# A change to a kernel

A Trainium2 kernel in Tile for eight cores. Each change is traced through the code before it is run; then its result is given, and at the end why.

## The inputs

From the reference program:

~~~python
D_MODEL = 2048
BATCH = 1
SEQ = 512
DEPTH = 1
GRID_W = 64
CTX_LEN = 256
HG_HEADS = 8
HG_DK = 128
HG_DV = 128
HG_WIDTH = HG_HEADS * HG_DV
HG_CHUNK = 32
ATT_HEADS = 8
ATT_KV_HEADS = 2
HEAD_DIM = 128
ATT_WIDTH = ATT_HEADS * HEAD_DIM
WINDOW = 128
ATT_BLOCK = 128
ROPE_THETA = 10000.0
D_MIX = HG_WIDTH + ATT_WIDTH
HG_COLS = 3 * HG_HEADS * HG_DK + 2 * HG_HEADS * HG_DV
ATT_COLS = (ATT_HEADS + 2 * ATT_KV_HEADS) * HEAD_DIM
IN_COLS = HG_COLS + ATT_COLS
D_FF = ((8 * D_MODEL + 3 * 256 - 1) // (3 * 256)) * 256
N_MOD = 6
RMS_EPS = 1e-6
NEG_INF = -1e30
LB_SLACK = 1.0
kernel_name = "hymba_style_hgrn2_window_gqa_dit_block"
_drawn_inputs = setup_float32
def setup_float32(seed: int = 0) -> dict:
    key = jax.random.key(0)
    ks = jax.random.split(key, 17)
    nrm = lambda k, shape, s: s * jax.random.normal(k, shape, jnp.float32)
    hg_lb = nrm(ks[9], (DEPTH + 1, 2, HG_HEADS * HG_DK), 0.1).at[DEPTH].add(LB_SLACK)
    return {
        "x": nrm(ks[0], (BATCH, SEQ, D_MODEL), 1.0),
        "c": nrm(ks[1], (BATCH, D_MODEL), 1.0),
        "ctx": nrm(ks[2], (BATCH, CTX_LEN, D_MODEL), 1.0),
        "c_ctx": nrm(ks[3], (D_MODEL,), 1.0),
        "w_mod": nrm(ks[4], (DEPTH, D_MODEL, N_MOD * D_MODEL), 0.5 * D_MODEL ** -0.5),
        "b_mod": nrm(ks[5], (DEPTH, N_MOD * D_MODEL), 0.01),
        "norm_mix_g": 1.0 + nrm(ks[6], (DEPTH, D_MODEL), 0.05),
        "norm_ffn_g": 1.0 + nrm(ks[7], (DEPTH, D_MODEL), 0.05),
        "w_in": nrm(ks[8], (DEPTH, D_MODEL, IN_COLS), D_MODEL ** -0.5),
        "hg_lb": hg_lb,
        "hg_norm_g": 1.0 + nrm(ks[10], (DEPTH, HG_DV), 0.05),
        "q_norm_g": 1.0 + nrm(ks[11], (DEPTH, HEAD_DIM), 0.05),
        "k_norm_g": 1.0 + nrm(ks[12], (DEPTH, HEAD_DIM), 0.05),
        "attn_sink": nrm(ks[13], (DEPTH, ATT_HEADS), 1.0),
        "w_out": nrm(ks[14], (DEPTH, D_MIX, D_MODEL), D_MIX ** -0.5),
        "w_gate_up": nrm(ks[15], (DEPTH, D_MODEL, 2 * D_FF), D_MODEL ** -0.5),
        "w_down": nrm(ks[16], (DEPTH, D_FF, D_MODEL), D_FF ** -0.5),
    }
def setup_float32(seed=0):
    import zlib
    import numpy as np
    out = dict(_drawn_inputs(seed))
    spreads = {}
    factors = {'ctx': 4.188,
     'b_mod': 5.477,
     'norm_mix_g': 5.85,
     'norm_ffn_g': 3.647,
     'hg_norm_g': 6.611,
     'q_norm_g': 8.0,
     'k_norm_g': 8.0,
     'attn_sink': 8.0}
    for name, (base, spread) in spreads.items():
        noise = np.random.default_rng([zlib.crc32(name.encode()), seed]).standard_normal(out[name].shape)
        drawn = base * np.exp(spread * noise) if base else spread * noise
        out[name] = __import__('jax').numpy.asarray(drawn.astype(out[name].dtype))
    for name, factor in factors.items():
        out[name] = (out[name] * factor).astype(out[name].dtype)
    return out
def setup_inputs():
    return {k: jnp.asarray(v).astype(jnp.bfloat16) for k, v in setup_float32(0).items()}
~~~

## The kernel

This version passes the check below.

~~~python
import numpy as np
import concourse.bass as bass
from concourse import mybir
BF = mybir.dt.bfloat16
F32 = mybir.dt.float32
U8 = mybir.dt.uint8
ALU = mybir.AluOpType
ACTF = mybir.ActivationFunctionType
AX = mybir.AxisListType.X
ALL = [list(range(8))]
EPS = 1e-6
def input_shard_spec():
    a = ("core_a", "core_b", "hbm")
    return {
        "ctx": (None, a, None),
        "hg_lb": (None, None, a),
        "attn_sink": (None, a),
        "w_out": (None, None, a),
        "w_down": (None, None, a),
    }
def _rope_table():
    p = np.arange(128)
    inv = 10000.0 ** (-np.arange(32, dtype=np.float64) / 32)
    row = np.stack([2 * n + p // 64 for n in range(4)], 1)[:, :, None] * inv
    col = (p % 64)[:, None] * inv
    parts = [np.cos(row), np.sin(row), -np.sin(row)]
    cparts = [np.cos(col), np.sin(col), -np.sin(col)]
    t = np.concatenate([a.reshape(128, 128) for a in parts] + cparts, 1)
    return np.ascontiguousarray(t.astype(np.float32))
def _ropek_table():
    inv = 10000.0 ** (-np.arange(32, dtype=np.float64) / 32)
    out = np.zeros((8, 96, 2, 2, 2, 32))
    out[:, :, 0] = 1.0
    for r in range(8):
        for p in range(64):
            for b, pos in enumerate((r, p)):
                out[r, p, 0, b, :, :] = np.cos(pos * inv)
                out[r, p, 1, b, 0] = -np.sin(pos * inv)
                out[r, p, 1, b, 1] = np.sin(pos * inv)
    return np.ascontiguousarray(out.reshape(768, 256).astype(np.float32))
def _consts():
    i = np.arange(128)
    s, t = i[:, None], i[None, :]
    same = (s // 64) == (t // 64)
    mf = (same & (s <= t)).astype(np.uint8)
    mb = (same & (s >= t)).astype(np.uint8)
    m = np.concatenate([np.tile(mf, (1, 4)), np.tile(mb, (1, 4))], 1)
    ident = (s == t).astype(np.float32)
    left = np.where(t >= s, 0.0, -1e30)
    right = np.where(t <= s, 0.0, -1e30)
    c = np.concatenate([ident, left, right], 1).astype(np.float32)
    return np.ascontiguousarray(m), np.ascontiguousarray(c)
def kernel(tc, ins, outs):
    nc = tc.nc
    out = outs[0]
    pid = nc.sync.partition_id()
    msk_np, cst_np = _consts()
    rope_d = nc.inline_tensor(_rope_table(), name="rope_table")
    ropek_d = nc.inline_tensor(_ropek_table(), name="ropek_table")
    msk_d = nc.inline_tensor(msk_np, name="mask_table")
    cst_d = nc.inline_tensor(cst_np, name="const_table")
    x = ins["x"][0]
    ctx = ins["ctx"][0]
    wmod = ins["w_mod"][0].rearrange("(p j) c -> p j c", p=128)
    win = ins["w_in"][0].rearrange("(j p) c -> p j c", p=128)
    wgu_d = ins["w_gate_up"][0].rearrange("(j p) c -> p j c", p=128)
    wo_d = ins["w_out"][0].rearrange("(j p) c -> p j c", p=128)
    wd_d = ins["w_down"][0]
    bmod = ins["b_mod"][0]
    from contextlib import ExitStack
    with ExitStack() as st:
        E = st.enter_context
        big = E(tc.tile_pool(name="big", bufs=1))
        sm = E(tc.tile_pool(name="sm", bufs=1))
        K = 1024
        def B(name, shape, dt, off, **kw):
            return big.tile(shape, dt, name=name, offset=int(off), **kw)
        def R2(name, shape, dt, off):
            return big.tile(shape, dt, name=name, tag="r_" + name, bufs=2, offset=int(off))
        def S2(name, shape, dt):
            return sm.tile(shape, dt, name=name, tag="s_" + name, bufs=2)
        Wf = B("Wf", [128, 2, 16, 128], BF, 0)
        Wi = B("Wi", [128, 16, 128], BF, 8 * K)
        Waq = B("Waq", [128, 16, 128], BF, 12 * K)
        Wqg = B("Wqg", [128, 2, 16, 128], BF, 16 * K)
        Wkv = [B("Wkv0", [128, 8, 512], BF, 24 * K), B("Wkv1", [128, 8, 512], BF, 96 * K)]
        hTl = B("hTl", [128, 16, 512], BF, 32 * K)
        hTc = B("hTc", [128, 16, 256], BF, 48 * K)
        xg_l = B("xg_l", [128, 8, 16, 64], BF, 56 * K)
        xg_c = B("xg_c", [128, 8, 16, 32], BF, 72 * K)
        HB = 104 * K
        tt = B("tt", [128, 2, 768], F32, HB)
        lf = B("lf", [128, 2, 768], F32, HB + 6 * K)
        pc = B("pc", [128, 2, 800], F32, HB + 12 * K)
        ek = B("ek", [128, 2, 768], F32, HB + 19 * K)
        eq = B("eq", [128, 2, 512], F32, HB + 25 * K)
        kinv = B("kinv", [128, 2, 768], BF, HB + 29 * K)
        qdec = B("qdec", [128, 2, 512], BF, HB + 32 * K)
        kiT = B("kiT", [128, 2, 6, 128], BF, HB + 34 * K)
        CG = B("CG", [128, 4, 2, 2, 32], F32, HB + 37 * K)
        SG = B("SG", [128, 4, 2, 2, 32], F32, HB + 39 * K)
        kv_all = B("kv_all", [128, 8, 2, 96], BF, HB + 41 * K)
        scm = B("scm", [128, 2, 512], BF, HB + 45 * K)
        qsb = B("qsb", [128, 512], F32, HB + 47 * K)
        x1g_all = [B("x1ga0", [128, 8, 2, 258], BF, 153 * K), B("x1ga1", [128, 8, 2, 256], BF, 162 * K)]
        mg_h = [B(f"mg_h{h}", [128, 8, 256], BF, (170 + 4 * h) * K) for h in range(2)]
        mg_a = [B(f"mg_a{h}", [128, 8, 256], BF, (178 + 4 * h) * K) for h in range(2)]
        wA = B("wA", [128, 16, 256], BF, 0)
        wB = B("wB", [128, 16, 256], BF, 24 * K)
        wC = B("wC", [128, 16, 256], BF, 8 * K)
        wD = B("wD", [128, 16, 256], BF, 16 * K)
        wE = B("wE", [128, 16, 256], BF, 32 * K)
        wF = B("wF", [128, 16, 128], BF, 40 * K)
        EN = mybir.EngineType
        E(tc.manual_schedule(engines={EN.SP, EN.Pool}))
        xs = B("xs", [96, 2048], BF, 32 * K)
        nc.sync.dma_start(xs[0:64, :], x[bass.ds(pid * 64, 64), :])
        nc.scalar.dma_start(xs[64:96, :], ctx[:, :])
        cc_in = sm.tile([128, 2, 16], BF, name="cc_in")
        nc.scalar.dma_start(cc_in[:, 0, :], ins["c"][0].rearrange("(p j) -> p j", p=128))
        nc.scalar.dma_start(cc_in[:, 1, :], ins["c_ctx"].rearrange("(p j) -> p j", p=128))
        identf = sm.tile([128, 128], F32, name="identf")
        nc.scalar.dma_start(identf[:], cst_d[:, 0:128])
        def wmload(chunk):
            t = big.tile([128, 16, 256], BF, name=f"wm{chunk}", tag="wm", bufs=3, offset=80 * K)
            nc.sync.dma_start(t[:], wmod[:, :, bass.ds(pid * 256 + chunk * 2048, 256)])
            return t
        def wload(g):
            o = pid * 128 + col_src[g]
            dst = Wf[:, g] if g < 2 else Wi[:] if g == 2 else Waq[:] if g == 3 else Wqg[:, g - 4]
            nc.sync.dma_start(dst, win[:, :, bass.ds(o, 128)])
        scr = sm.tile([1, 32], BF, name="scr")
        ngate = [0]
        def gate(ap):
            k_ = ngate[0]
            ngate[0] += 1
            nc.sync.dma_start(scr[0:1, k_:k_ + 1], ap)
        col_src = [1024, 2048, 3072, 5120, 0, 4096]
        wm_sc = wmload(1)
        wm_sh = wmload(0)
        rows = sm.tile([32, 128], BF, name="rows")
        nc.vector.memset(rows[:], 0.0)
        nc.sync.dma_start(rows[0:12, :], bmod.rearrange("(c n) -> c n", c=6)[:, bass.ds(pid * 256, 256)].rearrange("c (h p) -> c h p", h=2))
        nc.sync.dma_start(rows[12:14, :], ins["norm_mix_g"][0][bass.ds(pid * 256, 256)].rearrange("(h p) -> h p", h=2))
        nc.sync.dma_start(rows[14:16, :], ins["norm_ffn_g"][0][bass.ds(pid * 256, 256)].rearrange("(h p) -> h p", h=2))
        nc.scalar.dma_start(rows[16:20, :], ins["hg_lb"].rearrange("l d k -> (l d) k"))
        nc.scalar.dma_start(rows[20:21, :], ins["hg_norm_g"][:, :])
        wload(0)
        ident = sm.tile([128, 128], BF, name="ident")
        nc.vector.tensor_copy(ident[:], identf[:])
        ones_r = sm.tile([128, 1], BF, name="ones_r")
        nc.vector.memset(ones_r[:], 1.0)
        one_row = sm.tile([1, 128], BF, name="one_row")
        nc.vector.memset(one_row[:], 1.0)
        mhalf = sm.tile([128, 1], F32, name="mhalf")
        nc.vector.memset(mhalf[:], -0.5)
        modall = sm.tile([128, 8, 2, 2, 2], F32, name="modall")
        mymod = sm.tile([128, 2, 2, 2], F32, name="mymod")
        shf_all = sm.tile([128, 8, 2], BF, name="shf_all")
        shf_my = sm.tile([128, 2], BF, name="shf_my")
        ssq_all = [sm.tile([128, 8, 2], F32, name=f"ssqa{h}") for h in range(2)]
        ps1 = E(tc.tile_pool(name="ps1", bufs=1, space=bass.MemoryType.PSUM))
        PB = 2048
        def mm(shape=[128, 512], name="mm"):
            return ps1.tile(shape, F32, name=name, tag="mm", bufs=2, offset=2 * PB)
        def tr(shape, name="tr", dt=BF):
            return ps1.tile(shape, dt, name=name, tag="tr", bufs=2, offset=0)
        shared = [modall[:], xg_c[:], xg_l[:, :, 0:8, :], xg_l[:, :, 8:16, :], mg_a[0][:], mg_a[1][:], mg_h[0][:], mg_h[1][:], shf_all[:],
                  x1g_all[0][:, :, :, 0:256], x1g_all[1][:], ssq_all[0][:], ssq_all[1][:]]
        cm1 = tc.collective(replica_groups=ALL, shared_outs=[modall[:], xg_c[:], xg_l[:], kv_all[:], mg_a[0][:], mg_a[1][:], mg_h[0][:], mg_h[1][:], shf_all[:],
                            x1g_all[0][:], x1g_all[1][:], ssq_all[0][:], ssq_all[1][:]], sems=len(shared) + 1)
        cc1 = cm1.__enter__()
        S = cc1.sems
        nsem = [0]
        def ag(dst, src, pat, cc=None, sems=None, a2a=False):
            if cc is None:
                sem = S[nsem[0]]
                nsem[0] += 1
                cc = cc1
            else:
                sem = sems.pop(0)
            cc.remote_dma_broadcast_einops(dst, src, remote_sem=sem, **{"rearrange" if a2a else "repeat": pat})
            cc.wait_inc(sem, 16, acquire=[dst])
        def POW(ap, p=128, f=1):
            nc.gpsimd.tensor_tensor(ap, ap, mhalf[0:p, :].broadcast_to((p, f)), op=ALU.pow)
        junk = B("junk", [96, 2048], BF, 36 * K)
        ssx = sm.tile([96, 1], F32, name="ssx")
        nc.scalar.activation(junk[:], xs[:], ACTF.Square, accum_out=ssx[:])
        rx = sm.tile([96, 1], F32, name="rx")
        nc.vector.tensor_scalar(rx[:], ssx[:], 1.0 / 2048, EPS, op0=ALU.mult, op1=ALU.add)
        POW(rx[:], 96)
        sct = sm.tile([128, 2, 16], F32, name="sct")
        nc.scalar.activation(sct[:], cc_in[:], ACTF.Tanh, scale=0.5)
        scc = sm.tile([128, 2, 16], BF, name="scc")
        nc.vector.tensor_scalar(sct[:], sct[:], 0.5, 0.5, op0=ALU.mult, op1=ALU.add)
        nc.vector.tensor_tensor(scc[:], sct[:], cc_in[:], op=ALU.mult)
        xh = B("xh", [96, 2048], BF, 40 * K)
        xhl = B("xhl", [128, 16, 64], BF, HB + 25 * K)
        xhc = B("xhc", [128, 16, 32], BF, HB + 27 * K)
        for q in range(2):
            nc.vector.tensor_scalar(xh[:, q * 1024:(q + 1) * 1024], xs[:, q * 1024:(q + 1) * 1024], rx[:], None, op0=ALU.mult)
        for q in range(2):
            pt = tr([128, 8, 96])
            for j in range(8):
                jj = q * 8 + j
                nc.tensor.transpose(pt[:, j, :], xh[:, jj * 128:(jj + 1) * 128], ident[0:96, 0:96])
            nc.vector.tensor_copy(xhc[:, q * 8:(q + 1) * 8, :], pt[:, :, 64:96])
            nc.scalar.copy(xhl[:, q * 8:(q + 1) * 8, :], pt[:, :, 0:64])
        ag(xg_c[:], xhc[:], "R p j t -> S p R j t")
        ptr = tr([128, 32])
        nc.tensor.transpose(ptr[:], rows[:], ident[0:32, 0:32])
        cols = sm.tile([128, 32], F32, name="cols")
        nc.vector.tensor_copy(cols[:], ptr[:])
        bcol = lambda c: cols[:, 2 * c:2 * c + 2]
        pm = tr([128, 2, 2, 2], "pm", F32)
        for kind, wmt in ((0, wm_sc), (1, wm_sh)):
            for h in range(2):
                for j in range(16):
                    nc.tensor.matmul(pm[:, h, kind, :], wmt[:, j, h * 128:(h + 1) * 128], scc[:, :, j], start=(j == 0), stop=(j == 15))
        for h in range(2):
            nc.vector.tensor_scalar(mymod[:, h, 0, :], pm[:, h, 0, :], cols[:, 2 + h:3 + h], 1.0, op0=ALU.add, op1=ALU.add)
            nc.vector.tensor_scalar(mymod[:, h, 0, :], mymod[:, h, 0, :], cols[:, 12 + h:13 + h], None, op0=ALU.mult)
            nc.vector.tensor_scalar(mymod[:, h, 1, :], pm[:, h, 1, :], cols[:, h:h + 1], None, op0=ALU.add)
        ag(modall[:].rearrange("p r a b c -> p r (a b c)"), mymod[:].rearrange("p a b c -> p (a b c)"), "R p f -> S p R f")
        for q in range(2):
            ag(xg_l[:, :, q * 8:q * 8 + 8, :], xhl[:, q * 8:q * 8 + 8, :], "R p j t -> S p R j t")
        AB = sm.tile([128, 2, 2], F32, name="AB")
        lbt = sm.tile([128, 4], F32, name="lbt")
        nc.vector.tensor_sub(lbt[:, 0:2], cols[:, 16:18], cols[:, 18:20])
        nc.scalar.activation(lbt[:, 2:4], lbt[:, 0:2], ACTF.Tanh, scale=0.5)
        nc.vector.tensor_scalar(AB[:, 0, :], lbt[:, 2:4], -0.25, 0.25, op0=ALU.mult, op1=ALU.add)
        nc.vector.tensor_scalar(AB[:, 1, :], lbt[:, 2:4], 0.25, 0.75, op0=ALU.mult, op1=ALU.add)
        hng = sm.tile([128, 1], F32, name="hng")
        nc.vector.tensor_scalar(hng[:], cols[:, 20:21], 0.5, None, op0=ALU.mult)
        gate(xg_c[0:1, 0, 0, 0:1])
        wload(1)
        rope = sm.tile([128, 480], F32, name="rope")
        nc.sync.dma_start(rope[:], rope_d[:, :])
        kt = sm.tile([96, 2, 2, 2, 32], F32, name="kt")
        nc.sync.dma_start(kt[:].rearrange("p a b w f -> p (a b w f)"), ropek_d[bass.ds(pid * 96, 96), :])
        gb = sm.tile([128, 2, 128], BF, name="gb")
        nc.sync.dma_start(gb[:, 0, :], ins["q_norm_g"][0:1, :].broadcast_to((128, 128)))
        nc.sync.dma_start(gb[:, 1, :], ins["k_norm_g"][0:1, :].broadcast_to((128, 128)))
        for q in range(2):
            nc.sync.dma_start(Wkv[q][:], win[:, q * 8:q * 8 + 8, 6144:6656])
        for g in (2, 3):
            wload(g)
        msk = sm.tile([128, 2, 512], U8, name="msk")
        nc.sync.dma_start(msk[:], msk_d[:, :].rearrange("p (a b) -> p a b", a=2))
        mbf = sm.tile([128, 2, 128], F32, name="mbf")
        nc.sync.dma_start(mbf[:], cst_d[:, 128:384].rearrange("p (a b) -> p a b", a=2))
        sink = sm.tile([128, 1], BF, name="sink")
        nc.sync.dma_start(sink[:], ins["attn_sink"][0:1, 0:1].broadcast_to((128, 1)))
        wload(4)
        GUC = pid * 704
        def guload(dst, col, n):
            nc.sync.dma_start(dst, wgu_d[:, :, bass.ds(GUC + col, n)])
        nc.gpsimd.memset(scm[:], 0.0)
        nc.gpsimd.memset(pc[:, :, 0:1], 0.0)
        hof = B("hof", [128, 16, 96], F32, HB + 19 * K)
        hown = B("hown", [128, 16, 96], BF, HB + 29 * K)
        for lc, src, sl in ((1, xhc, slice(64, 96)), (0, xhl, slice(0, 64))):
            shp = (128, 16, sl.stop - sl.start)
            Gb = modall[:, :, :, 0, lc].rearrange("p r h -> p (r h)")[:, :, None].broadcast_to(shp)
            Hb = modall[:, :, :, 1, lc].rearrange("p r h -> p (r h)")[:, :, None].broadcast_to(shp)
            nc.gpsimd.tensor_tensor(hof[:, :, sl], src[:], Gb, op=ALU.mult)
            nc.gpsimd.tensor_tensor(hown[:, :, sl], hof[:, :, sl], Hb, op=ALU.add)
        gbf = sm.tile([128, 128], F32, name="gbf")
        nc.gpsimd.tensor_scalar(gbf[:], gb[:, 1, :], float(np.sqrt(128.0)), None, op0=ALU.mult)
        gv = gbf[0:96, :].rearrange("p (b w f) -> p b w f", b=2, w=2)
        nc.gpsimd.tensor_tensor(kt[:, 0], kt[:, 0], gv, op=ALU.mult)
        for two in range(2):
            nc.gpsimd.tensor_tensor(kt[:, 1, :, two, :], kt[:, 1, :, two, :], gv[:, :, 1 - two, :], op=ALU.mult)
        cosb = [rope[:, 0:128].rearrange("p (n f) -> p n f", n=4), rope[:, None, 384:416].broadcast_to((128, 4, 32))]
        sinb = [rope[:, 128:256].rearrange("p (n f) -> p n f", n=4), rope[:, None, 416:448].broadcast_to((128, 4, 32))]
        nsinb = [rope[:, 256:384].rearrange("p (n f) -> p n f", n=4), rope[:, None, 448:480].broadcast_to((128, 4, 32))]
        for b in range(2):
            for two in range(2):
                gsl = gb[:, 0, b * 64 + two * 32:b * 64 + two * 32 + 32][:, None, :].broadcast_to((128, 4, 32))
                gso = gb[:, 0, b * 64 + (1 - two) * 32:b * 64 + (1 - two) * 32 + 32][:, None, :].broadcast_to((128, 4, 32))
                nc.gpsimd.tensor_tensor(CG[:, :, b, two, :], cosb[b], gsl, op=ALU.mult)
                nc.gpsimd.tensor_tensor(SG[:, :, b, two, :], (nsinb if two == 0 else sinb)[b], gso, op=ALU.mult)
        def modul(dst, src, j, lc, on_act):
            R, h = j // 2, j % 2
            o_ = dst[:, j, :].rearrange("p (r t) -> p r t", r=8)
            if on_act:
                nc.scalar.activation(o_, src[:, :, j, :], ACTF.Identity, scale=modall[:, R, h, 0, lc:lc + 1], bias=modall[:, R, h, 1, lc:lc + 1])
            else:
                nc.vector.tensor_scalar(o_, src[:, :, j, :], modall[:, R, h, 0, lc:lc + 1], modall[:, R, h, 1, lc:lc + 1], op0=ALU.mult, op1=ALU.add)
        with tc.manual_schedule(engines={EN.Activation}):
            for j in range(16):
                modul(hTc, xg_c, j, 1, j % 3 == 2)
            for j in range(16):
                modul(hTl, xg_l, j, 0, j % 3 == 2)
            qoff = (256, 0)
            for d in range(2):
                fc = mm([128, 256], name="fc")
                for j in range(16):
                    nc.tensor.matmul(fc[:], Wf[:, d, j, :], hTc[:, j, :], start=(j == 0), stop=(j == 15))
                nc.scalar.activation(tt[:, 0, 0:256] if d == 0 else tt[:, 1, 512:768], fc[:], ACTF.Tanh, scale=0.5)
                fl = mm(name="fl")
                for j in range(16):
                    nc.tensor.matmul(fl[:], Wf[:, d, j, :], hTl[:, j, :], start=(j == 0), stop=(j == 15))
                nc.scalar.activation(tt[:, d, 256:768] if d == 0 else tt[:, d, 0:512], fl[:], ACTF.Tanh, scale=0.5)
            for d in range(2):
                nc.scalar.activation(lf[:, d, :], tt[:, d, :], ACTF.Ln, scale=AB[:, 0, d:d + 1], bias=AB[:, 1, d:d + 1])
            for d in range(2):
                nc.vector.tensor_tensor_scan(pc[:, d, 1:769], lf[:, d, :], lf[:, d, :], 0.0, op0=ALU.add, op1=ALU.bypass)
        def rope_mul(src, cg, sg_, n, p):
            ra = R2("ra", [128, 2, 2, 2, 32], F32, 68 * K)
            rb = R2("rb", [128, 2, 2, 2, 32], F32, 70 * K)
            pv = src.rearrange("p q (b w f) -> p q b w f", b=2, w=2)
            nc.vector.tensor_tensor(ra[0:p], pv, cg, op=ALU.mult)
            for w in range(2):
                nc.vector.tensor_tensor(rb[0:p, :, :, w, :], pv[:, :, :, 1 - w, :], sg_[:, :, :, w, :], op=ALU.mult)
            return ra, rb
        pkv = mm([96, 4, 128], name="pkv")
        for j in range(16):
            nc.tensor.matmul(pkv[:].rearrange("p a b -> p (a b)"), hown[:, j, :], Wkv[j // 8][:, j % 8, :], start=(j == 0), stop=(j == 15))
        ssk = sm.tile([96, 2], F32, name="ssk")
        for q in range(2):
            sqj = S2("sqj", [128, 128], BF)
            nc.scalar.activation(sqj[0:96, :], pkv[:, q, :], ACTF.Square, accum_out=ssk[:, q:q + 1])
        nc.vector.tensor_scalar(ssk[:], ssk[:], 128 * EPS, None, op0=ALU.add)
        POW(ssk[:], 96, 2)
        for d in range(2):
            nc.gpsimd.tensor_scalar(tt[:, d, :], tt[:, d, :], -1.0, AB[:, 0, d:d + 1], op0=ALU.add, op1=ALU.mult)
        nsink = sm.tile([128, 2], F32, name="nsink")
        nc.gpsimd.tensor_scalar(nsink[:, 0:1], sink[:], -1.0, None, op0=ALU.mult)
        nc.gpsimd.tensor_copy(nsink[:, 1:2], sink[:])
        mbias = sm.tile([128, 2, 128], BF, name="mbias")
        nc.gpsimd.tensor_copy(mbias[:], mbf[:])
        kvb = B("kvb", [96, 4, 128], BF, HB + 32 * K)
        nc.scalar.copy(kvb[:, 2:4, :], pkv[:, 2:4, :])
        rak, rbk = rope_mul(pkv[:, 0:2, :], kt[:, None, 0].broadcast_to((96, 2, 2, 2, 32)), kt[:, None, 1].broadcast_to((96, 2, 2, 2, 32)), 2, 96)
        qrk = R2("qr", [128, 2, 128], F32, 72 * K)
        nc.vector.tensor_tensor(qrk[0:96].rearrange("p q d -> p (q d)"), rak[0:96].rearrange("p q b w f -> p (q b w f)"), rbk[0:96].rearrange("p q b w f -> p (q b w f)"), op=ALU.add)
        for q in range(2):
            nc.vector.tensor_scalar(kvb[:, q, :], qrk[0:96, q, :], ssk[:, q:q + 1], None, op0=ALU.mult)
        pkt = tr([128, 4, 96], name="pkt")
        for q in range(4):
            nc.tensor.transpose(pkt[:, q, :], kvb[:, q, :], ident[0:96, 0:96])
        kvs = B("kvs", [128, 8, 2, 96], BF, 75 * K)
        pkt_v = pkt[:].rearrange("p (w h) t -> p h w t", h=2)
        nc.vector.tensor_copy(kvs[:, 0:4], pkt_v[:, 0:1].broadcast_to((128, 4, 2, 96)))
        nc.vector.tensor_copy(kvs[:, 4:8], pkt_v[:, 1:2].broadcast_to((128, 4, 2, 96)))
        ag(kv_all[:].rearrange("p r w t -> p r (w t)"), kvs[:].rearrange("p r w t -> p r (w t)"), "R p S f -> S p R f", a2a=True)
        wload(5)
        wm_gm = wmload(2)
        gate(kv_all[0:1, 0, 0, 0:1])
        wm_sf = wmload(4)
        xown = sm.tile([128, 4, 256], BF, name="xown")
        nc.sync.dma_start(xown[:], x[:, bass.ds(pid * 256, 256)].rearrange("(n p) c -> p n c", p=128))
        brow = sm.tile([1, 256], BF, name="brow")
        nc.sync.dma_start(brow[:], bmod[bass.ds(pid * 256 + 5 * 2048, 256)][None, :])
        vi = B("vi", [128, 6, 128], BF, 56 * K)
        vv = B("vv", [128, 6, 128], BF, 57.5 * K)
        pic = mm([128, 2, 128], name="pic")
        for i in range(2):
            for j in range(16):
                nc.tensor.matmul(pic[:, i, :], hTc[:, j, i * 128:(i + 1) * 128], Wi[:, j, :], start=(j == 0), stop=(j == 15))
        nc.scalar.copy(vi[:, 0:2, :], pic[:])
        pil = mm([128, 4, 128], name="pil")
        for i in range(4):
            for j in range(16):
                nc.tensor.matmul(pil[:, i, :], hTl[:, j, i * 128:(i + 1) * 128], Wi[:, j, :], start=(j == 0), stop=(j == 15))
        nc.scalar.copy(vi[:, 2:6, :], pil[:])
        for d in range(2):
            M = pc[:, d, 32:32 + 768].rearrange("p (c t) -> p c t", t=64)[:, :, 0:1]
            src = pc[:, d, 1:769] if d == 0 else pc[:, d, 0:768]
            nc.vector.tensor_tensor(lf[:, d, :].rearrange("p (c t) -> p c t", t=64), src.rearrange("p (c t) -> p c t", t=64),
                                    M.broadcast_to((128, 12, 64)), op=ALU.subtract)
            sgn = 1.0 if d == 0 else -1.0
            nc.scalar.activation(ek[:, d, :], lf[:, d, :], ACTF.Exp, scale=-sgn)
            nc.scalar.activation(eq[:, d, :], lf[:, d, qoff[d]:qoff[d] + 512], ACTF.Exp, scale=sgn)
            nc.vector.scalar_tensor_tensor(kinv[:, d, :], tt[:, d, :], -1.0, ek[:, d, :], op0=ALU.mult, op1=ALU.mult)
        dd = sm.tile([128, 2, 11], F32, name="dd")
        Mall = pc[:, :, 32:32 + 768].rearrange("p d (c t) -> p d c t", t=64)[:, :, :, 0]
        nc.vector.tensor_tensor(dd[:], Mall[:, :, 1:12], Mall[:, :, 0:11], op=ALU.subtract)
        nc.scalar.activation(dd[:], dd[:], ACTF.Exp)
        wm_hf = wmload(3)
        wo = B("wo", [128, 16, 256], BF, 48 * K)
        nc.sync.dma_start(wo[:], wo_d)
        guload(wA[:], 0, 256)
        guload(wB[:], 5632, 256)
        rqk = sm.tile([128, 4], F32, name="rqk")
        nrq = sm.tile([128, 4], F32, name="nrq")
        qTs = B("qTs", [128, 4, 128], BF, 59 * K)
        def aq_tiles(i2):
            pl = mm([128, 2, 128], name="pl")
            for i in range(2):
                for j in range(16):
                    nc.tensor.matmul(pl[:, i, :], hTl[:, j, (2 * i2 + i) * 128:(2 * i2 + i + 1) * 128], Waq[:, j, :], start=(j == 0), stop=(j == 15))
            sl = slice(2 * i2, 2 * i2 + 2)
            for i in range(2):
                sqj = S2("sqj", [128, 128], BF)
                nc.scalar.activation(sqj[:], pl[:, i, :], ACTF.Square, accum_out=rqk[:, 2 * i2 + i:2 * i2 + i + 1])
            nc.vector.tensor_scalar(rqk[:, sl], rqk[:, sl], 128 * EPS, None, op0=ALU.add)
            POW(rqk[:, sl], 128, 2)
            nc.gpsimd.tensor_scalar(nrq[:, sl], rqk[:, sl], -1.0, None, op0=ALU.mult)
            ra, rb = rope_mul(pl[:], CG[:, sl], SG[:, sl], 2, 128)
            qkb = R2("qkb", [128, 2, 128], BF, 74 * K)
            nc.vector.tensor_tensor(qkb[:].rearrange("p q d -> p (q d)"), ra[:].rearrange("p q b w f -> p (q b w f)"), rb[:].rearrange("p q b w f -> p (q b w f)"), op=ALU.add)
            pk = tr([128, 2, 128], name="pk2")
            for i in range(2):
                nc.tensor.transpose(pk[:, i, :], qkb[:, i, :], ident[:])
            nc.vector.tensor_copy(qTs[:, sl, :], pk[:])
        def v_tiles():
            vTc = B("vTc", [128, 768], BF, 60 * K)
            nc.scalar.copy(vTc[:, 0:256].rearrange("p (r t) -> p r t", r=8), kv_all[:, :, 1, 64:96])
            nc.vector.tensor_copy(vTc[:, 256:768].rearrange("p (r t) -> p r t", r=8), kv_all[:, :, 1, 0:64])
            pk = tr([128, 6, 128], name="pkv6")
            for b in range(6):
                nc.tensor.transpose(pk[:, b, :], vTc[:, b * 128:(b + 1) * 128], ident[:])
            nc.scalar.copy(vv[:], pk[:])
        vblk = [[0, 1, 2, 3, 4, 5], [2, 3, 4, 5, 0, 1]]
        Wst = [[B(f"Ws{d}{b}", [128, 128], F32, 62 * K + (2 * d + b) * 512) for b in range(2)] for d in range(2)]
        Rb = [B(f"Rb{d}", [128, 8, 128], BF, (64 + 2 * d) * K) for d in range(2)]
        order = [list(range(12)), list(range(11, -1, -1))]
        def kin_T(d):
            pk = tr([128, 6, 128], name="pkT")
            for b in range(6):
                nc.tensor.transpose(pk[:, b, :], kinv[:, d, b * 128:(b + 1) * 128], ident[:])
            nc.vector.tensor_copy(kiT[:, d, :, :], pk[:])
        def u_group(grp):
            pu2 = [ps1.tile([128, 2, 2, 128], F32, name="pu", tag=f"pu{h_}", bufs=2, offset=(4 + 2 * h_) * PB) for h_ in range(2)]
            for d in range(2):
                for u in range(4):
                    c = order[d][grp * 4 + u]
                    blk, half = c // 2, c % 2
                    nc.tensor.matmul(pu2[half][:, d, u // 2, :], kiT[half * 64:half * 64 + 64, d, blk, :], vi[half * 64:half * 64 + 64, vblk[d][blk], :], start=True, stop=True)
            for u in range(4):
                for d in range(2):
                    u_step(grp, d, u, pu2)
        def u_step(grp, d, u, pu2):
            if True:
                sidx = grp * 4 + u
                c = order[d][sidx]
                pu_u = pu2[c % 2][:, d, u // 2, :]
                cur, prev = Wst[d][sidx % 2], Wst[d][(sidx + 1) % 2]
                if sidx == 0:
                    nc.vector.tensor_copy(cur[:], pu_u)
                    return
                dc = dd[:, d, c - 1:c] if d == 0 else dd[:, d, c:c + 1]
                if sidx >= 4:
                    lc = c - 4 if d == 0 else c
                    nc.scalar.activation(Rb[d][:, lc, :], prev[:], ACTF.Copy, scale=dc)
                if sidx < 11:
                    nc.vector.scalar_tensor_tensor(cur[:], prev[:], dc, pu_u, op0=ALU.mult, op1=ALU.add)
        kin_T(0)
        kin_T(1)
        u_group(0)
        aq_tiles(0)
        u_group(1)
        aq_tiles(1)
        v_tiles()
        u_group(2)
        def mt(shape=[128, 512], name="mt"):
            return ps1.tile(shape, F32, name=name, tag="mt", bufs=2, offset=2 * PB)
        def tr1(shape, name="tr1", dt=BF):
            return ps1.tile(shape, dt, name=name, tag="tr1", bufs=1, offset=0)
        pq = mt(name="pq")
        for j in range(16):
            nc.tensor.matmul(pq[:], Wqg[:, 0, j, :], hTl[:, j, :], start=(j == 0), stop=(j == 15))
        nc.scalar.activation(qsb[:], pq[:], ACTF.Tanh, scale=0.5)
        nc.vector.scalar_tensor_tensor(qsb[:], qsb[:], 1.0, pq[:], op0=ALU.add, op1=ALU.mult)
        for d in range(2):
            nc.vector.scalar_tensor_tensor(qdec[:, d, :], qsb[:], 0.5, eq[:, d, :], op0=ALU.mult, op1=ALU.mult)
        oaT = sm.tile([128, 512], BF, name="oaT")
        Pn = {}
        def attn_front(n):
            kb = [b for b in (n - 1, n, n + 1) if 0 <= b < 4]
            nb = len(kb)
            ps_ = ps1.tile([128, 1024], F32, name="ps_", tag=f"s{n % 2}", bufs=1, offset=(4 if n % 2 == 0 else 6) * PB)
            nc.tensor.matmul(ps_[:, 256:512].rearrange("p (r t) -> p r t", r=8), qTs[:, n, :], kv_all[:, :, 0, 64:96], start=True, stop=True)
            nc.tensor.matmul(ps_[:, 512:512 + nb * 128].rearrange("p (r t) -> p r t", t=64), qTs[:, n, :], kv_all[:, 2 * kb[0]:2 * kb[-1] + 2, 0, 0:64], start=True, stop=False, skip_group_check=True)
            if n > 0:
                nc.tensor.matmul(ps_[:, 512:640], ident[:], mbias[:, 0, :], start=False, stop=(n == 3), skip_group_check=True)
            if n < 3:
                nc.tensor.matmul(ps_[:, 512 + (nb - 1) * 128:512 + nb * 128], ident[:], mbias[:, 1, :], start=False, stop=True, skip_group_check=True)
            nt = 2 + nb
            sc = ps_[:, 256:256 + nt * 128]
            mx = S2("mx", [128, 2], F32)
            nc.vector.reduce_max(mx[:, 0:1], sc, axis=AX)
            nc.vector.tensor_scalar(mx[:, 1:2], mx[:, 0:1], nrq[:, n:n + 1], nsink[:, 0:1], op0=ALU.mult, op1=ALU.min)
            P = big.tile([128, 640], BF, name="P", tag="r_P", bufs=4, offset=75 * K)
            sme = S2("sme", [128, 4], F32)
            nc.scalar.activation(P[:, 0:nt * 128], sc, ACTF.Exp, scale=rqk[:, n:n + 1], bias=mx[:, 1:2], accum_out=sme[:, 0:1])
            nc.scalar.activation(sme[:, 1:2], nsink[:, 1:2], ACTF.Exp, bias=mx[:, 1:2])
            nc.vector.tensor_tensor(sme[:, 2:3], sme[:, 0:1], sme[:, 1:2], op=ALU.add)
            nc.vector.reciprocal(sme[:, 3:4], sme[:, 2:3])
            nc.vector.tensor_scalar(P[:, 0:nt * 128], P[:, 0:nt * 128], sme[:, 3:4], None, op0=ALU.mult)
            Pn[n] = P
        def attn_back(n):
            kb = [b for b in (n - 1, n, n + 1) if 0 <= b < 4]
            nt = 2 + len(kb)
            P = Pn[n]
            pp = tr1([128, 5, 128], name="pp")
            for b in range(nt):
                nc.tensor.transpose(pp[:, b, :], P[:, b * 128:(b + 1) * 128], ident[:])
            PT = R2("PT", [128, 5, 128], BF, 72 * K)
            if n != 2:
                nc.vector.tensor_copy(PT[:, 0:nt, :], pp[:, 0:nt, :])
            else:
                nc.scalar.copy(PT[:, 0:nt, :], pp[:, 0:nt, :])
            po = mt([128, 128], "po")
            for b in range(nt):
                vb = b if b < 2 else 2 + kb[b - 2]
                nc.tensor.matmul(po[:], vv[:, vb, :], PT[:, b, :], start=(b == 0), stop=(b == nt - 1))
            if n % 2:
                nc.scalar.copy(oaT[:, n * 128:(n + 1) * 128], po[:])
            else:
                nc.vector.tensor_copy(oaT[:, n * 128:(n + 1) * 128], po[:])
        attn_front(0)
        attn_front(1)
        pgt = mt(name="pgt")
        for j in range(16):
            nc.tensor.matmul(pgt[:], Wqg[:, 1, j, :], hTl[:, j, :], start=(j == 0), stop=(j == 15))
        thg = B("thg", [128, 512], F32, HB + 6 * K)
        sg = sm.tile([128, 512], BF, name="sg")
        nc.scalar.activation(thg[:], pgt[:], ACTF.Tanh, scale=0.5)
        nc.vector.scalar_tensor_tensor(sg[:], thg[:], 1.0, pgt[:], op0=ALU.add, op1=ALU.mult)
        for d in range(2):
            psc = mt([128, 4, 128], name="psc")
            for i in range(4):
                o = qoff[d] + i * 128
                nc.tensor.matmul(psc[:, i, :], kinv[:, d, o:o + 128], qdec[:, d, i * 128:(i + 1) * 128], start=True, stop=True)
            nc.vector.copy_predicated(scm[:, d, :], msk[:, d, :], psc[:].rearrange("p a b -> p (a b)"))
        poT = ps1.tile([128, 512], F32, name="poT", tag="o", bufs=1, offset=PB)
        for i in range(4):
            for d in range(2):
                nc.tensor.matmul(poT[:, i * 128:(i + 1) * 128], vi[:, 2 + i, :], scm[:, d, i * 128:(i + 1) * 128], start=(d == 0 and i == 0), stop=False, skip_group_check=True)
        for s_ in range(8):
            for d in range(2):
                lc = s_ if d == 0 else 7 - s_
                nc.tensor.matmul(poT[:, lc * 64:(lc + 1) * 64], Rb[d][:, lc, :], qdec[:, d, lc * 64:(lc + 1) * 64], start=False, stop=True, skip_group_check=True)
        osq = B("osq", [128, 512], BF, HB + 4 * K)
        nc.scalar.activation(osq[:], poT[:], ACTF.Square)
        pss = tr1([128, 4], "pss", F32)
        for i in range(4):
            nc.tensor.matmul(pss[:, i:i + 1], osq[:, i * 128:(i + 1) * 128], ones_r[:], start=True, stop=True)
        rT = sm.tile([128, 4], F32, name="rT")
        nc.vector.tensor_scalar(rT[:], pss[:], 1.0 / 128, EPS, op0=ALU.mult, op1=ALU.add)
        POW(rT[:], 128, 4)
        def spread(dst, src, i):
            nc.tensor.matmul(dst, src[:, i:i + 1].broadcast_to((128, 128)), identf[:], start=True, stop=True)
        o1 = B("o1", [128, 512], F32, HB + 2 * K)
        nc.vector.scalar_tensor_tensor(o1[:], poT[:], hng[:], sg[:], op0=ALU.mult, op1=ALU.mult)
        ohT = sm.tile([128, 512], BF, name="ohT")
        def ro_half(hf):
            rso = mt([128, 256], name="rso")
            for i in range(2):
                spread(rso[:, i * 128:(i + 1) * 128], rT, 2 * hf + i)
            ts = slice(hf * 256, hf * 256 + 256)
            nc.vector.tensor_tensor(ohT[:, ts], o1[:, ts], rso[:], op=ALU.mult)
            ag(mg_h[hf][:], ohT[:, ts], "R p t -> S p R t")
        x1b = sm.tile([128, 2, 2, 256], BF, name="x1b")
        rsb = []
        def out_proj(hf):
            px1 = mt([128, 2, 256], name=f"px1{hf}")
            for part, src in ((1, mg_a), (0, mg_h)):
                for h in range(2):
                    for k_ in range(8):
                        nc.tensor.matmul(px1[:, h, :], wo[:, part * 8 + k_, h * 128:(h + 1) * 128], src[hf][:, k_, :],
                                         start=(part == 1 and h == 0 and k_ == 0), stop=(part == 0 and k_ == 7), skip_group_check=True)
            return px1
        def x1_post(hf, px1):
            ts = slice(hf * 256, hf * 256 + 256)
            x1T = R2("x1T", [128, 2, 256], F32, HB + 8 * K)
            x1s = R2("x1s", [128, 2, 256], BF, HB + 12 * K)
            x1q = R2("x1q", [128, 2, 256], BF, HB + 14 * K)
            for h in range(2):
                nc.vector.scalar_tensor_tensor(x1T[:, h, :], px1[:, h, :], gtm[:, h:h + 1], xTo[:, h, ts], op0=ALU.mult, op1=ALU.add)
                nc.scalar.activation(x1s[:, h, :], x1T[:, h, :], ACTF.Copy, scale=Gf[:, h:h + 1])
            ag(x1g_all[hf][:, :, :, 0:256], x1s[:], "R p h t -> S p R h t")
            return x1T, x1q
        def x1_ssq(hf, x1T, x1q):
            nc.scalar.activation(x1q[:], x1T[:], ACTF.Square)
            pq_ = tr1([128, 2], "pq_", F32)
            for i in range(2):
                for h in range(2):
                    nc.tensor.matmul(pq_[:, i:i + 1], x1q[:, h, i * 128:(i + 1) * 128], ones_r[:], start=(h == 0), stop=(h == 1))
            ssq_s = R2("ssq_s", [128, 2], F32, HB + 16 * K)
            nc.vector.tensor_copy(ssq_s[:], pq_[:])
            ag(ssq_all[hf][:], ssq_s[:], "R p t -> S p R t")
            nc.vector.tensor_copy(x1b[:, hf], x1T[:])
        r1s = {}
        def rstd_a(hf):
            r1 = sm.tile([128, 2], F32, name=f"r1{hf}")
            nc.gpsimd.tensor_tensor(ssq_all[hf][:, 0:4], ssq_all[hf][:, 0:4], ssq_all[hf][:, 4:8], op=ALU.add)
            nc.gpsimd.tensor_tensor(ssq_all[hf][:, 0:2], ssq_all[hf][:, 0:2], ssq_all[hf][:, 2:4], op=ALU.add)
            nc.gpsimd.tensor_tensor(r1[:], ssq_all[hf][:, 0], ssq_all[hf][:, 1], op=ALU.add)
            nc.gpsimd.tensor_scalar(r1[:], r1[:], 1.0 / 2048, EPS, op0=ALU.mult, op1=ALU.add)
            POW(r1[:], 128, 2)
            r1s[hf] = r1
        def rstd(hf):
            r1 = r1s[hf]
            pr = tr1([128, 256], "pr", F32)
            for i in range(2):
                spread(pr[:, i * 128:(i + 1) * 128], r1, i)
            r_ = B(f"rsb{hf}", [128, 256], F32, (74 + hf) * K)
            nc.scalar.copy(r_[:], pr[:])
            rsb.append(r_)
        x1tok = B("x1tok", [128, 4, 256], BF, 72 * K)
        def x1_tok(n):
            px = tr1([128, 2, 128], name="px2")
            for h in range(2):
                nc.tensor.transpose(px[:, h, :], x1b[:, n // 2, h, (n % 2) * 128:(n % 2) * 128 + 128], ident[:])
            nc.vector.tensor_copy(x1tok[:, n, :], px[:].rearrange("p a b -> p (a b)"))
        act_all = [B(f"act{h}", [128, 8, 6, 256], BF, (104 + 24 * h) * K) for h in range(2)]
        y_all = [B(f"y{n}", [128, 8, 256], BF, (56 + 4 * n) * K) for n in range(4)]
        act_my = [B(f"actm{h}", [128, 6, 256], BF, (170 + 3 * h) * K) for h in range(2)]
        bias = sm.tile([128, 11], F32, name="bias")
        def fft(shape, name):
            return ps1.tile(shape, F32, name=name, tag="ff", bufs=6, offset=2 * PB)
        def wcol(t):
            if t < 5:
                return ((wA, wC, wE)[t // 2], (t % 2) * 128)
            if t == 5:
                return (wE, 128)
            u = t - 6
            return (wB, u * 128) if u < 2 else (wD, (u - 2) * 128) if u < 4 else (wF, 0)
        def gate_mm(hf, tt_):
            xa = x1g_all[hf]
            n = 257 if hf == 0 else 256
            dst = fft([128, n], f"pg{tt_ % 2}")
            w_, o_ = wcol(tt_)
            for kt in range(16):
                nc.tensor.matmul(dst[:], w_[:, kt, o_:o_ + 128], xa[:, kt // 2, kt % 2, 0:n], start=(kt == 0), stop=(kt == 15))
            if hf == 0:
                nc.vector.tensor_copy(bias[:, tt_:tt_ + 1], dst[:, 256:257])
            return dst[:, 0:256]
        def gate_up(hf, t, mid=None):
            pg = gate_mm(hf, t)
            pu_ = gate_mm(hf, t + 6) if t < 5 else None
            if mid:
                mid()
            g1 = R2("g1", [128, 256], F32, 176 * K)
            gs = R2("gs", [128, 256], BF, 180 * K)
            nc.vector.tensor_tensor(g1[:], pg, rsb[hf][:], op=ALU.mult)
            if t < 5:
                u1 = R2("u1", [128, 256], F32, 178 * K)
                nc.scalar.activation(gs[:], g1[:], ACTF.Silu, bias=bias[:, t:t + 1])
                nc.vector.tensor_tensor(u1[:], pu_, rsb[hf][:], op=ALU.mult)
                nc.vector.scalar_tensor_tensor(act_my[hf][:, t, :], u1[:], bias[:, t + 6:t + 7], gs[:], op0=ALU.add, op1=ALU.mult)
            else:
                u2 = R2("u2", [64, 256], BF, 181 * K)
                nc.scalar.activation(gs[0:64, :], g1[0:64, :], ACTF.Silu, bias=bias[0:64, 5:6])
                nc.scalar.activation(u2[:], g1[64:128, :], ACTF.Identity, bias=bias[64:128, 5:6])
                nc.vector.tensor_tensor(act_my[hf][0:64, 5, :], gs[0:64, :], u2[:], op=ALU.mult)
        def late_weights():
            gtf = sm.tile([128, 256], F32, name="gtf")
            pgf = fft([128, 256], "pgf")
            for j in range(16):
                nc.tensor.matmul(pgf[:], scc[:, 0, j:j + 1].broadcast_to((128, 128)), wm_gf[:, j, :], start=(j == 0), stop=False)
            nc.tensor.matmul(pgf[:], one_row[:], brow[:], start=False, stop=True)
            nc.scalar.copy(gtf[:], pgf[:])
            wd = B("wd", [128, 8, 6, 256], BF, 80 * K)
            for r in range(8):
                nc.sync.dma_start(wd[:, r, 0:5, :], wd_d[704 * r:704 * r + 640, :].rearrange("(t p) c -> p t c", p=128))
            nc.sync.dma_start(wd[0:64, :, 5, :], wd_d.rearrange("(r f) c -> f r c", f=704)[640:704])
            return gtf, wd
        def down(n, cc, T):
            hf, o = n // 2, (n % 2) * 128
            py = fft([128, 256], "py")
            first = True
            for t in range(6):
                for r in range(8):
                    kp = 128 if t < 5 else 64
                    nc.tensor.matmul(py[:], act_all[hf][0:kp, r, t, o:o + 128], wd[0:kp, r, t, :], start=first, stop=(t == 5 and r == 7))
                    first = False
            y1 = R2("y1", [128, 256], F32, 182 * K)
            nc.vector.tensor_tensor(y1[:], py[:], gtf[:], op=ALU.mult)
            yb = R2("yb", [128, 256], BF, 184 * K)
            nc.vector.tensor_tensor(yb[:], y1[:], x1tok[:, n, :], op=ALU.add)
            ag(y_all[n][:], yb[:], "R p c -> S p R c", cc, T)
            nc.sync.dma_start(out[0, n * 128:(n + 1) * 128, :].rearrange("p (r c) -> p r c", r=8), y_all[n][:])
        attn_front(2)
        attn_front(3)
        E(tc.manual_schedule(engines={EN.PE}))
        attn_back(0)
        attn_back(1)
        ro_half(0)
        ag(mg_a[0][:], oaT[:, 0:256], "R p t -> S p R t")
        gate(mg_h[0][0:1, 0, 0:1])
        gate(mg_a[0][0:1, 0, 0:1])
        ro_half(1)
        pm2 = ps1.tile([128, 3, 2], F32, name="pm2", tag="pm2", bufs=1, offset=PB)
        def mod2(kind):
            wmt = (wm_gm, wm_sf, wm_hf)[kind]
            for h in range(2):
                for j in range(16):
                    nc.tensor.matmul(pm2[:, kind, h:h + 1], wmt[:, j, h * 128:(h + 1) * 128], scc[:, 0, j:j + 1], start=(j == 0), stop=(j == 15))
        for kind in range(3):
            mod2(kind)
        xTo = sm.tile([128, 2, 512], BF, name="xTo")
        for h in range(2):
            px = tr1([128, 4, 128], name="px")
            for n in range(4):
                nc.tensor.transpose(px[:, n, :], xown[:, n, h * 128:(h + 1) * 128], ident[:])
            nc.vector.tensor_copy(xTo[:, h, :], px[:].rearrange("p a b -> p (a b)"))
        gtm = sm.tile([128, 2], F32, name="gtm")
        Gf = sm.tile([128, 2], F32, name="Gf")
        nc.vector.tensor_tensor(gtm[:], pm2[:, 0, :], bcol(2), op=ALU.add)
        nc.vector.tensor_tensor(Gf[:], pm2[:, 1, :], bcol(4), op=ALU.add)
        nc.vector.scalar_tensor_tensor(Gf[:], Gf[:], 1.0, cols[:, 14:16], op0=ALU.add, op1=ALU.mult)
        nc.vector.tensor_tensor(shf_my[:], pm2[:, 2, :], bcol(3), op=ALU.add)
        ag(shf_all[:], shf_my[:], "R p f -> S p R f")
        nc.vector.tensor_copy(x1g_all[0][:, :, :, 256], shf_all[:])
        px = out_proj(0)
        x1a = x1_post(0, px)
        guload(wC[:], 256, 256)
        gate(x1g_all[0][0:1, 0, 0, 0:1])
        guload(wD[:], 5632 + 256, 256)
        attn_back(2)
        attn_back(3)
        ag(mg_a[1][:], oaT[:, 256:512], "R p t -> S p R t")
        x1_ssq(0, *x1a)
        rstd_a(0)
        guload(wE[:, :, 0:192], 512, 192)
        guload(wE[:, :, 192:256], 5632 + 640, 64)
        guload(wF[:], 5632 + 512, 128)
        wm_gf = wmload(5)
        def mid():
            rstd(0)
            mid.px = out_proj(1)
            for hf in range(2):
                nc.vector.memset(act_my[hf][64:128, 5, :], 0.0)
        gate_up(0, 0, mid)
        px = mid.px
        x1a = x1_post(1, px)
        gate_up(0, 1)
        x1_ssq(1, *x1a)
        rstd_a(1)
        x1_tok(0)
        x1_tok(1)
        cm1.__exit__(None, None, None)
        sh2 = [act_all[0][:], act_all[1][:]] + [y_all[n][:] for n in range(4)]
        with tc.collective(replica_groups=ALL, shared_outs=sh2, sems=8) as cc2:
            T = list(cc2.sems)
            for hf in range(2):
                for t in range(6):
                    if hf == 1 or t > 1:
                        gate_up(hf, t)
                    if hf == 0 and t in (2, 3):
                        x1_tok(t)
                    if hf == 0 and t == 4:
                        rstd(1)
                    if t in (2, 5):
                        p = t // 3
                        ag(act_all[hf][:, :, 3 * p:3 * p + 3, :], act_my[hf][:, 3 * p:3 * p + 3, :], "R p t c -> S p R t c", cc2, T)
                if hf == 0:
                    gtf, wd = late_weights()
            for n in range(4):
                down(n, cc2, T)
~~~

## The check

Each version is built for the chip and then run in the instruction-level simulator with its race detector on. The run must end, and the outputs must be finite and agree with the reference within bounds. A version can fail by a data race, a semaphore race, a deadlock, NaN or inf, wrong values, a read of memory that it has not written, or a refusal by the build. The simulator fills memory that was never written with NaN and refuses most reads of bytes that still belong to an earlier tile. Tile gives a tile its slot at its first write; tiles of one tag take their slots in the order in which the code first writes them, while other ready work may be reordered; a deadlock over slots is found when the kernel is built.

## Change 1, to the kernel above

~~~diff
--- before.py
+++ after.py
@@ -423,7 +423,7 @@
                 nc.tensor.transpose(pk[:, b, :], kinv[:, d, b * 128:(b + 1) * 128], ident[:])
             nc.vector.tensor_copy(kiT[:, d, :, :], pk[:])
         def u_group(grp):
-            pu2 = [ps1.tile([128, 2, 2, 128], F32, name="pu", tag=f"pu{h_}", bufs=2, offset=(4 + 2 * h_) * PB) for h_ in range(2)]
+            pu2 = [ps1.tile([128, 2, 2, 128], F32, name="pu", tag=f"pu{h_}", bufs=1, offset=(6 + h_) * PB) for h_ in range(2)]
             for d in range(2):
                 for u in range(4):
                     c = order[d][grp * 4 + u]
@@ -465,7 +465,7 @@
         nc.scalar.activation(qsb[:], pq[:], ACTF.Tanh, scale=0.5)
         nc.vector.scalar_tensor_tensor(qsb[:], qsb[:], 1.0, pq[:], op0=ALU.add, op1=ALU.mult)
         for d in range(2):
-            nc.vector.scalar_tensor_tensor(qdec[:, d, :], qsb[:], 0.5, eq[:, d, :], op0=ALU.mult, op1=ALU.mult)
+            (nc.vector if d == 0 else nc.gpsimd).scalar_tensor_tensor(qdec[:, d, :], qsb[:], 0.5, eq[:, d, :], op0=ALU.mult, op1=ALU.mult)
         oaT = sm.tile([128, 512], BF, name="oaT")
         Pn = {}
         def attn_front(n):
@@ -503,6 +503,11 @@
                 nc.vector.tensor_copy(PT[:, 0:nt, :], pp[:, 0:nt, :])
             else:
                 nc.scalar.copy(PT[:, 0:nt, :], pp[:, 0:nt, :])
+            Pn[n] = PT
+        def attn_pv(n):
+            kb = [b for b in (n - 1, n, n + 1) if 0 <= b < 4]
+            nt = 2 + len(kb)
+            PT = Pn[n]
             po = mt([128, 128], "po")
             for b in range(nt):
                 vb = b if b < 2 else 2 + kb[b - 2]
@@ -512,7 +517,12 @@
             else:
                 nc.vector.tensor_copy(oaT[:, n * 128:(n + 1) * 128], po[:])
         attn_front(0)
-        attn_front(1)
+        for d in range(2):
+            psc = tr1([128, 4, 128], "psc", F32) if d == 0 else mt([128, 4, 128], name="psc")
+            for i in range(4):
+                o = qoff[d] + i * 128
+                nc.tensor.matmul(psc[:, i, :], kinv[:, d, o:o + 128], qdec[:, d, i * 128:(i + 1) * 128], start=True, stop=True)
+            nc.vector.copy_predicated(scm[:, d, :], msk[:, d, :], psc[:].rearrange("p a b -> p (a b)"))
         pgt = mt(name="pgt")
         for j in range(16):
             nc.tensor.matmul(pgt[:], Wqg[:, 1, j, :], hTl[:, j, :], start=(j == 0), stop=(j == 15))
@@ -520,12 +530,7 @@
         sg = sm.tile([128, 512], BF, name="sg")
         nc.scalar.activation(thg[:], pgt[:], ACTF.Tanh, scale=0.5)
         nc.vector.scalar_tensor_tensor(sg[:], thg[:], 1.0, pgt[:], op0=ALU.add, op1=ALU.mult)
-        for d in range(2):
-            psc = mt([128, 4, 128], name="psc")
-            for i in range(4):
-                o = qoff[d] + i * 128
-                nc.tensor.matmul(psc[:, i, :], kinv[:, d, o:o + 128], qdec[:, d, i * 128:(i + 1) * 128], start=True, stop=True)
-            nc.vector.copy_predicated(scm[:, d, :], msk[:, d, :], psc[:].rearrange("p a b -> p (a b)"))
+        attn_front(1)
         poT = ps1.tile([128, 512], F32, name="poT", tag="o", bufs=1, offset=PB)
         for i in range(4):
             for d in range(2):
@@ -553,7 +558,6 @@
                 spread(rso[:, i * 128:(i + 1) * 128], rT, 2 * hf + i)
             ts = slice(hf * 256, hf * 256 + 256)
             nc.vector.tensor_tensor(ohT[:, ts], o1[:, ts], rso[:], op=ALU.mult)
-            ag(mg_h[hf][:], ohT[:, ts], "R p t -> S p R t")
         x1b = sm.tile([128, 2, 2, 256], BF, name="x1b")
         rsb = []
         def out_proj(hf):
@@ -679,12 +683,16 @@
         attn_front(3)
         E(tc.manual_schedule(engines={EN.PE}))
         attn_back(0)
+        ro_half(0)
+        ag(mg_h[0][:], ohT[:, 0:256], "R p t -> S p R t")
+        attn_pv(0)
         attn_back(1)
-        ro_half(0)
+        ro_half(1)
+        attn_pv(1)
         ag(mg_a[0][:], oaT[:, 0:256], "R p t -> S p R t")
+        ag(mg_h[1][:], ohT[:, 256:512], "R p t -> S p R t")
         gate(mg_h[0][0:1, 0, 0:1])
         gate(mg_a[0][0:1, 0, 0:1])
-        ro_half(1)
         pm2 = ps1.tile([128, 3, 2], F32, name="pm2", tag="pm2", bufs=1, offset=PB)
         def mod2(kind):
             wmt = (wm_gm, wm_sf, wm_hf)[kind]
@@ -713,7 +721,9 @@
         gate(x1g_all[0][0:1, 0, 0, 0:1])
         guload(wD[:], 5632 + 256, 256)
         attn_back(2)
+        attn_pv(2)
         attn_back(3)
+        attn_pv(3)
         ag(mg_a[1][:], oaT[:, 256:512], "R p t -> S p R t")
         x1_ssq(0, *x1a)
         rstd_a(0)
~~~

### Trace

1. Hunks in order.
   - `u_group`: tags `pu0`/`pu1` go from two slots at banks 4-5 and 6-7 to one slot each at banks 6 and 7.
   - `qdec[:, 1]` moves to gpsimd.
   - `attn_back` is split. It now ends at `Pn[n] = PT`, and `attn_pv` holds the `po` matmuls and the copy to `oaT`.
   - The `psc` loop moves before `pgt`. Its d=0 tile uses tag `tr1` (bank 0) and its d=1 tile uses `mt`.
   - `attn_front(1)` moves after `sg`.
   - `ro_half` loses its `ag`, which moves to the call sites.
   - The tail order becomes back 0, ro 0, ag mg_h0, pv 0, back 1, ro 1, pv 1, ag mg_a0, ag mg_h1.
   - `attn_pv(2)` and `attn_pv(3)` are added.

2. `pu` size and indices. `[128, 2, 2, 128]` F32 is 2 x 2 x 128 x 4 = 2048 bytes, exactly one bank. Offsets 6*PB and 7*PB are banks 6 and 7. Group 0, d=0 has c = 0,1,2,3, so half is 0,1,0,1 and u//2 is 0,0,1,1. For d=1, c = 11,10,9,8 gives half 1,0,1,0. Each tile therefore receives four distinct [d, u//2] blocks, each with `start=True, stop=True`. The Trainium skill's PSUM page says a first matmul clears only written-bits over the bank, not data, so finished neighbours survive.

3. Can one slot per tag deadlock? Group 1 needs the slot that group 0 holds. Group 0's readers are `tensor_copy(cur, pu_u)` at sidx 0 and `scalar_tensor_tensor(cur, prev, dc, pu_u)` at sidx 1-3. They need `dd` and the previous `Wst`, nothing from group 1. Group 1 (sidx 4-7) adds the `Rb` activations, which read `prev` and `dd` only. In group 2, sidx 11 never reads its block, so release follows the other readers and the write itself. PE stands still between groups at worst, and no cycle forms.

4. Banks 4-5 and 6-7 in `attn_front`. `s0` is at 4*PB and `s1` at 6*PB, each 4 KiB. `s0` no longer meets any `pu` tile, so front 0 may start while `u_group(2)` still runs. It reads `qTs[:, 0]`, `nrq`, `rqk`, `mbias` and `kv_all`, all written by `aq_tiles(0)` or earlier. For n=0, nb=2 and nt=4. The read is columns 256-767, and the writes are 256-511 and 512-767, so it is fully covered. `s1` covers banks 6-7, which both `pu` tiles occupy. Overlap by address at fixed offsets orders it behind their release, and the pu readers wait for nothing in front 1.

5. Is the gpsimd `qdec` legal? Operands are `qsb` (SBUF F32), `eq` (SBUF F32) and the output `qdec` (SBUF BF), with immediate 0.5 and mult/mult. None is in PSUM, so the GpSimd ban does not apply. The Trainium skill does not say whether this engine takes a scalar_tensor_tensor form; it shows GpSimd elementwise as slower but workable. This remains a residual build risk.

6. Ordering of that write. Pool is under `manual_schedule`, so it follows code order: `nrq` of `aq_tiles(1)`, then `qdec[:, 1]`, later `POW(rT[:], 128, 4)`. Does Pool wait on something behind itself? `qsb` comes from `pq`, which needs an `mt` slot over the old `mm` banks. The last `mm` tile is `pl` of `aq_tiles(1)`, whose readers are the Squares and `rope_mul`, neither after Pool's new instruction. No cycle follows. `qdec` lies at HB+32K..34K with d=1 at HB+33K..34K. The earlier tenant `kvb` covers HB+32K..33K, so its bytes do not meet the moved half. Readers of `qdec[:, 1]`, the `psc` d=1 and `poT` matmuls, get a tracked cross-engine dependency.

7. `psc` in bank 0. `tr1([128, 4, 128], "psc", F32)` is 2048 bytes, one bank, and the parameter order (shape, name, dt) matches. Earlier `tr` tiles occupy banks 0 and 1; the last is `pkv6`. Does any `tr` consumer depend on `psc`? `vv`, `qTs` and `kiT` come before it and do not read `scm`. The `psc` tile is drained by `copy_predicated(scm[:, 0])`, which needs `msk` and the gpsimd memset of `scm`, both long issued. `pss` is the next `tr1` user and depends on `scm` through `poT` and `osq`, so it comes after that drain anyway. The copy takes one PSUM input, within the VectorE limit.

8. `mt` slots. The code order is now `pq`, `psc` (d=1), `pgt`, then `rso`0, `po`0, `rso`1, `po`1, `px10`. With two slots, `pgt` reuses the slot of `pq`, freed by the `qsb` operations. `rso`1 needs `rso`0 drained by the `ohT` multiply. `po`1 needs `po`0 drained into `oaT[:, 0:128]`, and `px10` needs `rso`1 drained. None of these readers needs later PE work.

9. PE is manual in the tail. The sequence is `pp`0 transposes, `rso`0, `po`0, `pp`1, `rso`1, `po`1, `pm2`. `pp`1 reuses bank 0 after `PT`0 is copied, and that copy needs only `pp`0. `PT` has two slots (72K, 1280 bytes each), so back 1 does not disturb `PT`0. `rso` needs `rT`, from `pss` and Pool, all emitted earlier. `pm2` in bank 1 waits for `poT`, whose readers are `osq` and `o1`.

10. Does `Pn` carry the right tile? `attn_front(n)` stores P, `attn_back(n)` reads P before replacing it with `PT`, and `attn_pv(n)` reads `PT`. Calls for n = 0..3 all run front, back, pv in that order. Each `oaT` half is complete before its `ag`: pv 0 and 1 before mg_a[0], pv 2 and 3 before mg_a[1].

11. Semaphores. Calls of `ag` on `cc1` are: xg_c, modall, two xg_l, kv_all, mg_h0, mg_a0, mg_h1, shf, x1g0, mg_a1, ssq0, x1g1, ssq1 = 14. `sems=len(shared) + 1` is 13 + 1 = 14, and each call takes its own. The order of calls is the same as before and equal on all cores; only their place among the compute changed. The mg_h1 send reads `ohT[:, 256:512]`, written by `ro_half(1)` above it. `gate(mg_h[0])` and `gate(mg_a[0])` still follow their exchanges, so the SP queue meets no later producer.

12. Does moving mg_h1 ahead of the gates reach live bytes? mg_h1 sits at 174K..178K. `act_my` and `g1`, which reuse that region, are first written in `mid` after `out_proj(1)` or later. Nothing earlier lives there.

13. Weighing: slot reuse, bank overlap, queue order and semaphore count all close. The riskiest new access is the gpsimd write of `qdec[:, 1]`, closed for ordering by the tracked dependency into `psc` and `poT`, with the instruction's acceptance as the remaining doubt. The forecast is a pass, with a build refusal as the likeliest alternative.

Verdict before the run: it passes the check (chance of passing: 79 in 100).

### Result

The version was refused by the build.

~~~text
ValueError: I-868: Engine Pool is invalid for TensorScalarPtr instruction. Must be DVE. A scalar_tensor_tensor runs only on the Vector engine (DVE), and the compiler refuses the program. Use nc.vector.scalar_tensor_tensor
~~~

## Trying a fix

The message says that engine Pool is invalid for a TensorScalarPtr instruction, since `scalar_tensor_tensor` runs only on the Vector engine. Step 5 of the trace left exactly this acceptance open. In the `qdec` loop, `(nc.vector if d == 0 else nc.gpsimd).scalar_tensor_tensor(...)`, set by the change, gives Pool that form at d=1. No other printed line calls it on `nc.gpsimd`. The repair has to form 0.5 * `qsb` * `eq[:, 1]` from forms Pool already runs: a `tensor_scalar` that halves `eq[:, 1, :]` in place, then a `tensor_tensor` multiply into `qdec[:, 1, :]`, as `hown` is formed. `eq[:, 1, :]` has no later reader, whereas halving `qsb` would touch d=0. Returning d=1 to the Vector engine would also build, but gives up the move to Pool.

~~~diff
--- before.py
+++ after.py
@@ -466,5 +466,9 @@
         nc.vector.scalar_tensor_tensor(qsb[:], qsb[:], 1.0, pq[:], op0=ALU.add, op1=ALU.mult)
         for d in range(2):
-            (nc.vector if d == 0 else nc.gpsimd).scalar_tensor_tensor(qdec[:, d, :], qsb[:], 0.5, eq[:, d, :], op0=ALU.mult, op1=ALU.mult)
+            if d == 0:
+                nc.vector.scalar_tensor_tensor(qdec[:, d, :], qsb[:], 0.5, eq[:, d, :], op0=ALU.mult, op1=ALU.mult)
+            else:
+                nc.gpsimd.tensor_scalar(eq[:, d, :], eq[:, d, :], 0.5, None, op0=ALU.mult)
+                nc.gpsimd.tensor_tensor(qdec[:, d, :], qsb[:], eq[:, d, :], op=ALU.mult)
         oaT = sm.tile([128, 512], BF, name="oaT")
         Pn = {}
~~~

Both Pool forms and their dtypes already occur in the kernel, all operands are in SBUF, and halving is exact short of underflow. Pool waits for `eq` and `qsb`, neither of which needs later Pool work. No tile or semaphore is added. The refusal may have hidden a fault in the moved `psc`, the single `pu` slots or the reordered tail, but slot order there closes on a recount. A pass is clearly likelier. Chance of passing: 88 in 100.

The patched version passed the check.

The run confirms that Pool takes the halving and the multiply. The patch cures the fault for the check and keeps the move to Pool; it gives up one instruction for two in d = 1. It was not run on a chip. "As `hown` is formed" holds for the form and dtypes only, since `hown` uses `ALU.add`. The constant could instead sit in a scaled copy of `qsb`. That the Vector engine "would also build" was not tested.

## Why change 1 failed

The rule that decides the case comes from the message: a scalar_tensor_tensor may be issued only on the Vector engine, wherever its operands lie. Before the change the loop issued both values of d through `nc.vector`, which kept these lines legal. The operands play no part, since `qsb`, `eq` and `qdec` are all in SBUF.

On a chip. The build refuses this version, so no program exists and nothing reaches a chip.

The trace in hindsight. Step 5 went wrong. It asked whether the gpsimd `qdec` is legal, then tested where the operands lie and the immediate: "None is in PSUM, so the GpSimd ban does not apply." Memory legality was taken to leave only a small doubt about the instruction form. The step did name that doubt, "a residual build risk", and step 13 named a build refusal as the likeliest alternative, yet the chance of passing stayed at 79.

The passing code gave a hint. Among its elementwise work Pool receives `tensor_tensor`, `tensor_scalar`, `tensor_copy` and `memset`, while each `scalar_tensor_tensor`, for `kinv`, `qsb`, `sg`, `o1` and the rest, stands on `nc.vector`. The edited line was the first to break that pattern. That is evidence and not proof; the rule itself is in the message.

Steps 3, 4, 8 and 11 hold on a recount. The patched version keeps the changes that they cover and passed.

To carry over. When a change moves an instruction to another engine, check that the engine accepts that instruction form as well as its operands' memories; a `scalar_tensor_tensor` is refused on Pool, while a plain `tensor_tensor` is issued there throughout this kernel.
